# A change to a kernel

A Trainium2 kernel in Tile. Each change is traced through the code before it is run; then its result is given, and at the end why.

## The inputs

From the reference program:

~~~python
D_MODEL = 1024
BATCH = 1
SEQ = 256
DEPTH = 2
N_MIXERS = 2
N_A_LAYERS = (DEPTH + 1) // 2
N_B_LAYERS = DEPTH // 2
N_VRES = max(N_B_LAYERS - 1, 0)
D_FF = 2816
CHUNK = 128
D_SGU = 2 * D_MODEL
SGU_GROUPS = 16
SGU_GROUP_DIM = D_SGU // SGU_GROUPS
RWKV_HEAD = 64
RWKV_HEADS = D_MODEL // RWKV_HEAD
DECAY_LORA = 64
AAA_LORA = 64
MV_LORA = 32
GATE_LORA = 160
GN_EPS = 64e-5
LN_EPS = 1e-5
DN_ALPHA = (2 * DEPTH) ** 0.25
DN_BETA = (8 * DEPTH) ** -0.25
kernel_name = "hybrid_sgu_rwkv7_macaron_deepnorm"
_first_inputs = setup_inputs
_narrow_inputs = setup_inputs
~~~

The reference program's inputs, by name, type and shape:

~~~text
x: float32 [1, 256, 1024]
ln_g: float32 [2, 3, 1024]
ln_b: float32 [2, 3, 1024]
ffn_w_in: float32 [2, 2, 1024, 5632]
ffn_w_out: float32 [2, 2, 2816, 1024]
sgu_w_in: float32 [1, 1024, 4096]
sgu_b_in: float32 [1, 4096]
sgu_ln_g: float32 [1, 2048]
sgu_ln_b: float32 [1, 2048]
sgu_w_sp: float32 [1, 16, 128, 128]
sgu_b_sp: float32 [1, 16, 128]
sgu_w_out: float32 [1, 2048, 1024]
rwkv_mu: float32 [1, 6, 1024]
rwkv_w_rkv: float32 [1, 3, 1024, 1024]
rwkv_w0: float32 [1, 1024]
rwkv_w1: float32 [1, 1024, 64]
rwkv_w2: float32 [1, 64, 1024]
rwkv_a0: float32 [1, 1024]
rwkv_a1: float32 [1, 1024, 64]
rwkv_a2: float32 [1, 64, 1024]
rwkv_v0: float32 [0, 1024]
rwkv_v1: float32 [0, 1024, 32]
rwkv_v2: float32 [0, 32, 1024]
rwkv_g1: float32 [1, 1024, 160]
rwkv_g2: float32 [1, 160, 1024]
rwkv_k_k: float32 [1, 1024]
rwkv_k_a: float32 [1, 1024]
rwkv_r_k: float32 [1, 16, 64]
rwkv_gn_g: float32 [1, 1024]
rwkv_gn_b: float32 [1, 1024]
rwkv_w_o: float32 [1, 1024, 1024]
~~~

## The kernel

This version passes the check below. Parts that the changes do not touch are left out, as marked.

~~~python
import contextlib
import math
import numpy as np
import concourse.bacc as bacc
import concourse.bass as bass
import concourse.tile as tile
from concourse import mybir
from concourse.bass_utils import run_bass_kernel_spmd
F32 = mybir.dt.float32
F32R = mybir.dt.float32r
AF = mybir.ActivationFunctionType
ALU = mybir.AluOpType
AX = mybir.AxisListType
PSUM = bass.MemoryType.PSUM
# ... lines 15 to 21 stand in the diff
NB = DFF // 256
DSGU = 2048
ALPHA = 4 ** 0.25
LN_EPS = 1e-5
GN_EPS = 64e-5
KAPPA = math.exp(-0.5)
NH = 16
LOAD_AHEAD = 8
SPLIT_AHEAD = 5
NOSYNC = mybir.DependencyInfo(mybir.DependencyClass.NoSync, mybir.DependencyReason.DATA)
ONCE = {"mu", "muT", "bsp", "bspT", "wc"}
N_RAW, N_W, N_WX, N_S4 = 4, 4, 6, 22
AHEAD = 4
def consts():
    i = np.arange(P)
    same = (i[:, None] // 64) == (i[None, :] // 64)
    tri = (same & (i[:, None] <= i[None, :])).astype(np.float32)
    s, t = (i % 64)[:, None], np.arange(64)[None, :]
    mask = np.concatenate([(s < t), (s <= t)], 1).astype(np.float32)
    return {
        "c_ident": np.eye(P, dtype=np.float32),
        "c_tri": tri, "c_mask": mask,
        "c_one": np.ones((1, D), np.float32),
        "c_eye32": np.eye(32, dtype=np.float32).reshape(1, 1024),
    }
class Stream:
    def __init__(self, tc, raw, wh, wl):
        self.tc, self.nc, self.raw, self.wh, self.wl = tc, tc.nc, raw, wh, wl
        self.units, self.loaded, self.done = [], [], []
        self.last, self.shut, self.native = {}, [], set()
        self.ext, self.turn, self.top = None, 0, -1
        self.ring = [None] * (N_W + N_WX)
    def add(self, parts):
        self.units.append(parts)
        return len(self.units) - 1
    def free(self, now, v):
        shut = min((i for i in self.shut if i > now), default=1 << 30)
        n = N_W + (N_WX if self.ext and self.last[v] < shut else 0)
        for d in range(n):
            t = (self.turn + d) % n
            u = self.ring[t]
            if u is None or self.last[u] <= now:
                return t
        return None
    def load(self, now, upto=None):
        while len(self.loaded) < (upto or len(self.units)):
            v = len(self.loaded)
            o = v - N_RAW
            if o >= 0 and (len(self.done) <= o or o in self.native and self.last[o] > now):
                break
            t = self.raw.tile([P, 1024], F32, tag="raw", name=f"raw{v}")
            for view, src in self.units[v]:
                self.nc.sync.dma_start(view(t), src)
            self.loaded.append(t)
    def advance(self, now, ahead, upto=None):
# ... lines 77 to 80 left out
        while len(self.done) < min(n, self.top + 1 + ahead, len(self.loaded)):
# ... lines 82 to 94 left out
            nc.scalar.copy(h, raw)
# ... lines 96 to 100 left out
    def get(self, i):
        return self.done[i]
class Builder:
# ... lines 104 to 125 left out
    def flush(self):
# ... lines 127 to 129 left out
    def after(self, inst, other):
        self.tc.add_manual_dep(inst.ins, other.ins.name, NOSYNC, reason="slot")
    def w(self, key):
        return self.ws.get(self.uid[key])
    def run(self, first):
        for i, (_, keys, _) in enumerate(self.ops):
            for k in keys:
                if k not in self.uid:
                    self.uid[k] = self.ws.add(self.defs[k])
                    if k[0] in self.native:
                        self.ws.native.add(self.uid[k])
# ... lines 141 to 146 left out
    def s4(self, name, dt=F32, x=False):
        self.n += 1
        if x:
            return self.xpool.tile([P, 1024], dt, tag="s4x", name=f"{name}_{self.n}", bufs=2 * N_WX)
        return self.sp.tile([P, 1024], dt, tag="s4", name=f"{name}_{self.n}")
# ... lines 152 to 157 left out
    def tpb(self):
        return self.bank(self.tp, "tp", "tp")
    def accb(self):
        return self.bank(self.accp, "acc", "acc")
# ... lines 162 to 167 left out
    def split(self, h, l, src):
        self.nc.scalar.copy(h, src)
        self.nc.vector.tensor_tensor(l, src, h.bitcast(F32), op=ALU.subtract)
    def transpose8(self, src, evac, qs=(0, 1)):
        for q in qs:
            ps = self.tpb()
            for j in range(4):
                k = q * 4 + j
                self.nc.tensor.transpose(ps[:, j * P:(j + 1) * P], src[:, k * P:(k + 1) * P], self.ident)
            evac(q, ps)
    def to_cm(self, src):
# ... lines 179 to 182 left out
        self.transpose8(src, evac)
        return h, l
    def bcast(self, src, name):
        t = self.s4(name)
        self.nc.sync.dma_start(t, src.partition_broadcast(P))
# ... lines 188 to 194 left out
    def moments(self, st, eps):
# ... lines 196 to 199 left out
        nc.vector.tensor_scalar(ve, mv[:, 1:2], eps, None, op0=ALU.add)
        return mv, self.rsqrt(ve, 1)
    def affine(self, y, mv, rs, g, b, out):
        nc = self.nc
        nc.vector.scalar_tensor_tensor(y, y, mv[:, 0:1], g, op0=ALU.subtract, op1=ALU.mult)
        nc.vector.scalar_tensor_tensor(out, y, rs, b, op0=ALU.mult, op1=ALU.add)
    def layer_norm(self, acc, x, c, gb, store=None):
        nc = self.nc
        y = self.s4("y")
        st = self.small("st", [P, 2, 6])
        for n in range(2):
            s = slice(n * 512, n * 512 + 512)
            nc.vector.scalar_tensor_tensor(y[:, s], acc[n], c, x[:, s], op0=ALU.mult, op1=ALU.add)
# ... lines 213 to 215 left out
        for n in range(2):
            s = slice(n * 512, n * 512 + 512)
            self.affine(y[:, s], mv, rs, gb[0][:, s], gb[1][:, s], xn[:, s])
# ... lines 219 to 233 left out
    def def_cols(self, key, src, cols):
        v = src.rearrange("(k p) f -> p k f", p=P)
# ... lines 236 to 245 left out
    def def_rows(self, key, src):
        self.defs[key] = [(lambda t: t, src)]
    def proj_both(self, key, xs, done, between=None):
        st = {}
# ... lines 250 to 257 left out
        for i, (us, m) in enumerate((([0, 1], 0), ([0, 1], 1), ([2, 3], 0), ([2, 3], 1))):
            for fn in (between or {}).get(i, ()):
                self.op(fn)
            self.op(go(m, us), *[(key, u) for u in us])
    def proj_seq(self, key, m, xs, done, between=None):
        st = {}
# ... lines 264 to 271 left out
        for i in range(2):
            for fn in (between or {}).get(i, ()):
                self.op(fn)
            self.op(go([2 * i, 2 * i + 1]), (key, 2 * i), (key, 2 * i + 1))
    def ffn(self, i, j, S, hooks=(), store=None):
# ... lines 277 to 284 left out
        st = {"xs": [None, None], "h": {}, "hT": {}, "n": [0, 0]}
# ... lines 286 to 289 left out
        def start():
            st["acc"] = [[self.accb() for n in range(2)] for m in range(2)]
        def done(c):
            def f(m, ps):
# ... lines 294 to 298 left out
                nc.vector.tensor_tensor(hb[:, o:o + 256], hb[:, o + 256:o + 512], ps[:, 256:512], op=ALU.mult)
            return f
        def T(c):
            def f():
                ps = self.tpb()
# ... lines 304 to 324 left out
        def ln(m):
            def f():
                S["x"][m] = self.layer_norm(st["acc"][m], S["x"][m], 0.5 / ALPHA, st["gb"], store and store[m])
            return f
        def gb():
            st["gb"] = self.load_gb(i, 2 * j)
# ... lines 331 to 336 left out
        self.flush()
# ... lines 338 to 342 left out
        for c in range(2, NB):
            if c == 4:
                self.op(gb)
# ... lines 346 to 365 left out
    def sgu(self, S):
# ... lines 367 to 375 left out
        st = {"xs": [None, None], "p": {}, "pT": {}, "u": {}, "n": [0, 0], "bc": {}}
# ... lines 377 to 398 left out
        def start4():
            st["bu"] = [self.bcast(bin_[h * D:(h + 1) * D], "bu") for h in range(2)]
            st["acc"] = [[self.accb() for n in range(2)] for m in range(2)]
        def vdone(p):
            def f(m, ps):
                h, s = p // 2, slice((p % 2) * 512, (p % 2) * 512 + 512)
                v = st["v"][m][h][:, s]
                nc.vector.tensor_tensor(v, ps, st["bv"][h][:, s], op=ALU.add)
# ... lines 407 to 417 left out
        def wspT(h):
            def f():
                def evac(q, ps):
                    nc.scalar.copy(st["wT"][h][:, q * 512:q * 512 + 512], ps)
                self.transpose8(st["wsp"][h], evac)
            return f
        def bspT():
            ps = self.tpb()
# ... lines 426 to 428 left out
        def udone(p):
            def f(m, ps):
# ... lines 431 to 436 left out
                nc.vector.tensor_tensor(u, ps, st["bu"][h][:, s], op=ALU.add)
                nc.scalar.activation(u, u, AF.Gelu)
            return f
        def M(p):
            def f():
                for m in range(2):
                    ps = self.tpb()
# ... lines 444 to 448 left out
                    for i in range(4):
# ... lines 450 to 452 left out
                        nc.vector.scalar_tensor_tensor(u, ps[:, s], st["bsp"][:, g:g + 1], u,
                                                       op0=ALU.add, op1=ALU.mult)
            return f
        def T(p):
            def f():
                for m in range(2):
                    ps = self.tpb()
# ... lines 460 to 476 left out
        def ln(m):
            def f():
                S["x"][m] = self.layer_norm(st["acc"][m], S["x"][m], 1.0 / ALPHA, st["gb"])
            return f
        def gb():
            st["gb"] = self.load_gb(0, 1)
# ... lines 483 to 485 left out
        self.flush()
# ... lines 487 to 510 left out
        self.op(gb)
# ... lines 512 to 528 left out
    def rwkv(self, S):
        nc = self.nc
        a = {k[5:]: v for k, v in self.a.items() if k.startswith("rwkv_")}
        V, G, A = nc.vector, nc.gpsimd, nc.scalar
        mm = nc.tensor.matmul
        rw = lambda n, h, m: ("rw", n, h, m if {(n, 0), (n, 1)} & NATIVE else 0)
        for n in range(3):
            for h in range(2):
                for m in range(2):
                    self.def_cols(rw(n, h, m), a["w_rkv"][0, n], [h * 512])
                    if (n, m) in NATIVE:
                        self.native.add(rw(n, h, m))
        for k in range(8):
            self.def_rows(("rwo", k), a["w_o"][0, k * P:(k + 1) * P, :])
        st = {"xs": {}, "E": {}, "kk": [None, None], "kp": [None, None], "a": [None, None],
              "R": [None, None], "KB": [None] * 4, "KBT": {}, "A": {}, "VU": [None] * 4, "vb": [None, None],
# ... lines 545 to 556 left out
                st[n] = t
        def start():
            mu, w = st["mu"], st["w1a1"]
            w4 = w.rearrange("p (k i e) -> p k i e", k=8, i=2)
            ps = self.tpb()
            nc.tensor.transpose(ps[:, :48], mu, self.ident[:48, :48])
            muT = self.small("muT", [P, 48])
            V.tensor_copy(muT, ps[:, :48])
            wm = self.s4("w1a1m")
            wm4 = wm.rearrange("p (k i e) -> p k i e", k=8, i=2)
            for k in range(8):
                for i in range(2):
                    c = (3 + i) * 8 + k
                    A.activation(wm4[:, k, i, :], w4[:, k, i, :], AF.Copy, scale=muT[:, c:c + 1])
            st["mu"], st["w1a1"] = muT, (w, wm)
        def lora_g():
            st["g1"] = []
            for q in range(2):
                t = self.s4("g1")
                nc.sync.dma_start(t[:, :640].rearrange("p (k e) -> p k e", k=4),
                                  a["g1"][0, q * 512:q * 512 + 512, :].rearrange("(k p) e -> p k e", p=P))
                st["g1"].append(t)
        def lora_g2():
            t = self.s4("g2")
            nc.sync.dma_start(t, a["g2"][0, 0:P, :])
            t2 = self.s4("g2b")
            nc.sync.dma_start(t2[:32, :], a["g2"][0, P:160, :])
            st["g2"] = (t, t2)
        def params(*names):
            def f():
                for n in names:
                    src = a[n][0].rearrange("h j -> (h j)") if n == "r_k" else a[n][0]
                    st[n] = self.bcast(src, n)
            return f
        half = lambda q: slice(q * 512, q * 512 + 512)
        def cm(m, q):
            def f():
                if q == 0:
                    st["xf"][m], st["xx"][m] = self.s4("xf"), self.s4("xx")
                xf, xx = st["xf"][m], st["xx"][m]
                self.transpose8(S["x"][m], lambda q, ps: A.copy(xf[:, half(q)], ps), (q,))
                x3 = xf.rearrange("p (k t) -> p k t", k=8)
                d3 = xx.rearrange("p (k t) -> p k t", k=8)
                k = slice(q * 4, q * 4 + 4)
                V.tensor_tensor(d3[:, k, 1:P], x3[:, k, 0:P - 1], x3[:, k, 1:P], op=ALU.subtract)
                if m == 0:
                    V.tensor_scalar(d3[:, k, 0:1], x3[:, k, 0:1], -1.0, None, op0=ALU.mult)
                else:
                    p3 = st["xf"][0].rearrange("p (k t) -> p k t", k=8)
# ... lines 606 to 612 stand in the diff
                G.tensor_tensor(out[:, half(q)], out[:, half(q)], st["xf"][m][:, half(q)], op=ALU.add)
                return
            for k in range(4 * q, 4 * q + 4):
                s = slice(k * P, k * P + P)
                behind(V.scalar_tensor_tensor(out[:, s], st["xx"][m][:, s], st["mu"][:, n * 8 + k:n * 8 + k + 1],
                                              st["xf"][m][:, s], op0=ALU.mult, op1=ALU.add))
        def mix_in(n, m, q):
            def f():
                if q == 0:
                    t = st["mix", n, m] = self.s4("mix", x=True)
                    if n > 2 or (n, m) in NATIVE:
                        st["xs"][n, m] = t
                    else:
                        st["xs"][n, m] = self.s4("mh", F32R, x=True), self.s4("ml", F32R, x=True)
                t, xs = st["mix", n, m], st["xs"][n, m]
                mix(n, m, q, t)
                if isinstance(xs, tuple):
                    self.split(xs[0][:, half(q)], xs[1][:, half(q)], t[:, half(q)])
            return f
        def lora1(m):
            def f():
                ps = self.tpb()
                for i, x in enumerate((st["xf"][m], st["xx"][m])):
                    for k in range(8):
                        s = slice(k * P, k * P + P)
                        mm(ps[:, :P], lhsT=st["w1a1"][i][:, s], rhs=x[:, s], start=i + k == 0, stop=i + k == 8)
                th, ah = self.small(f"th{m}", [65, P]), self.small(f"ah{m}", [65, P])
                V.memset(th[64:65, :], 1.0)
                V.memset(ah[64:65, :], 1.0)
                A.activation(th[:64, :], ps[:64, :P], AF.Tanh)
                A.copy(ah[:64, :], ps[64:128, :P])
                st["th", m], st["ah", m] = th, ah
            return f
        def lora2(m, n, name, th):
            def f():
                if n == 0:
                    st[name, m] = self.s4(name)
                ps = self.accb()
                mm(ps, lhsT=st[th, m], rhs=st[name][:65, half(n)], start=True, stop=True)
                A.activation(st[name, m][:, half(n)], ps, AF.Sigmoid)
            return f
        def decay(m, n):
            def f():
                if n == 0:
                    st["E"][m] = [self.s4(e) for e in ("Ep", "Em", "Ex")]
                Ep, Em, Ex = st["E"][m]
                s = half(n)
                ps = self.accb()
                mm(ps, lhsT=self.tri, rhs=st["w2", m][:, s], start=True, stop=True)
                A.activation(Ep[:, s], ps, AF.Exp, scale=-KAPPA)
                A.activation(Em[:, s], ps, AF.Exp, scale=KAPPA)
            return f
        def decay_x(m):
            def f():
                Ep, Em, Ex = st["E"][m]
                for c in range(2):
                    r = c * 64
                    DX.dma_start(Ex[r + 1:r + 64, :], Ep[r:r + 63, :])
                    DX.dma_start(Ex[r:r + 1, :], a_one)
            return f
        def decay_w(m):
            def f():
                if m == 0:
                    st["wc"] = self.small("wc", [P, 4, 8])
                for c in range(2 - m):
                    ch = 2 * m + c
                    DW.dma_start(self.dW[ch:ch + 1, :], st["E"][m][0][c * 64 + 63:c * 64 + 64, :])
                    DW.dma_start(st["wc"][:, ch, :], self.dW[ch].rearrange("(k p) -> p k", p=P))
            return f
        def kdone(h):
            def f(m, ps):
                if h == 0:
                    st["kk"][m], st["kp"][m] = self.s4("kk"), self.s4("kp")
                s = slice(h * 512, h * 512 + 512)
                V.tensor_tensor(st["kk"][m][:, s], ps, st["k_k"][:, s], op=ALU.mult)
                A.copy(st["kp"][m][:, s], ps)
            return f
        heads = lambda t: t.rearrange("p (h j) -> p h j", j=64)
        per_head = lambda t, n=NH: t.unsqueeze(2).broadcast_to([P, n, 64])
        def kprep(m, h):
            def f():
                s = half(h)
                kk, kp, at = st["kk"][m][:, s], st["kp"][m][:, s], st["a2", m][:, s]
                if h == 0:
                    st["sq", m] = self.s4("sq")
                sq = st["sq", m][:, s]
                A.activation(sq, kk, AF.Square)
                ss = self.small("ss", [P, 8])
                V.tensor_reduce(ss, heads(sq), axis=AX.X, op=ALU.add)
                V.tensor_scalar(ss, ss, 1e-24, None, op0=ALU.max)
                rn = self.rsqrt(ss, 8)
                V.scalar_tensor_tensor(sq, at, -1.0, st["k_a"][:, s], op0=ALU.add, op1=ALU.mult)
                V.scalar_tensor_tensor(kp, sq, 1.0, kp, op0=ALU.add, op1=ALU.mult)
                V.tensor_tensor(heads(kk), heads(kk), per_head(rn, 8), op=ALU.mult)
                V.tensor_tensor(at, at, kk, op=ALU.mult)
            return f
        lo, hi = slice(0, 64), slice(64, 128)
        def zb(m, h):
            def f():
                s = half(h)
                Ep, Em, Ex = st["E"][m]
                st["Z", m], st["B", m] = st["kk"][m], st["a2", m]
                kk, bt = st["Z", m][:, s], st["B", m][:, s]
                V.scalar_tensor_tensor(kk, kk, -1.0, Ex[:, s], op0=ALU.mult, op1=ALU.mult)
                V.tensor_tensor(bt, bt, Em[:, s], op=ALU.mult)
            return f
        def kn(m, h):
            def f():
                st["K", m] = st["E"][m][1]
                k = st["K", m][:, half(h)]
                V.tensor_tensor(k, st["kp"][m][:, half(h)], k, op=ALU.mult)
            return f
        def kb(m):
            def f():
                kn, bn = st["K", m], st["B", m]
                k0 = self.s4("KB")
                st["KB"][2 * m] = k0
                G.dma_start(k0[lo, :], kn[lo, :])
                G.dma_start(k0[hi, :], bn[lo, :])
                if m == 0:
                    k1 = self.s4("KB")
                    st["KB"][1] = k1
                    G.dma_start(k1[hi, :], kn[hi, :])
                    G.dma_start(k1[lo, :], bn[hi, :])
            return f
        def rdone(h):
# ... lines 739 to 751 stand in the diff
                if h == 0:
                    st["vb"][m] = self.s4("vb")
                A.copy(st["vb"][m][:, h * 512:h * 512 + 512], ps)
            return f
        def vu(m, c):
            def f():
                t = st["VU"][2 * m + c] = self.s4("VU")
                r = slice(c * 64, c * 64 + 64)
                A.copy(t[r, :], st["vb"][m][r, :])
            return f
        def bonus(m, n):
            def f():
# ... lines 764 to 769 stand in the diff
        def stash(m):
            def f():
                G.dma_start(self.dX[m], S["x"][m])
            return f
        def unstash(m):
            def f():
                S["x"][m] = self.s4("x")
                nc.sync.dma_start(S["x"][m], self.dX[m])
            return f
        def cm_zr(m, z, q):
            def f():
                if z == 0 and q == 0:
                    st["ZR", m] = [self.s4("ZR", x=True) for q in range(2)]
                src = st["R"][m][0] if z else st["Z", m]
                def evac(q, ps):
                    A.copy(st["ZR", m][q].rearrange("p (b c z t) -> p b c z t", b=4, c=2, z=2)[:, :, :, z, :],
                           ps.rearrange("p (b c t) -> p b c t", b=4, c=2))
                self.transpose8(src, evac, (q,))
            return f
        def cm_kb(m, i, q):
            def f():
                if i == 1 and q == 0:
                    st["KBT", m] = [self.s4("KBT") for q in range(2)]
                def evac(q, ps):
                    t = st["KBT", m][q].rearrange("p (b x) -> p b x", b=4)
                    for c in range(2):
                        o = c * P + 64 * (c ^ i)
# ... lines 797 to 804 stand in the diff
            def f():
                if c == 0 and m == 0:
                    st["D"], st["Aof"] = self.s4("D"), self.s4("Aof")
                b0 = (m * 16 + c * 8) * 32
                D, Of = (st[k][:, b0:b0 + 256] for k in ("D", "Aof"))
                ps = self.tpb()
                for pr in range(8):
                    for e in range(2):
                        pp = slice(e * 64, e * 64 + 64)
                        o = (pr % 4) * 256 + c * P
                        ob = o + 64 * (1 - c)
                        mm(ps[pp, pr * 64:pr * 64 + 64], lhsT=st["KBT", m][pr // 4][pp, ob:ob + 64],
                           rhs=st["ZR", m][pr // 4][pp, o:o + 64], start=True, stop=True,
                           tile_position=(e * 64, e * 64))
                p3 = ps.rearrange("p (b t) -> p b t", b=8)
                for out, k in ((Of, 32), (D, 0)):
                    V.tensor_tensor(out.rearrange("p (b t) -> p b t", b=8), p3[:, :, k:k + 32],
                                    self.mask[:, k:k + 32].unsqueeze(1).broadcast_to([P, 8, 32]), op=ALU.mult)
                for e in range(2):
                    r = slice(e * 64 + 32, e * 64 + 64)
                    A.copy(D[r, :], Of[r, :])
            return f
        def scores(m, c, q):
            def f():
                ch = 2 * m + c
                if q == 0:
                    st["A"][ch] = [self.s4("A", x=m == 0) for e in range(2)]
                ps = [self.tpb() for e in range(2)]
                for i in range(4):
                    for e in range(2):
                        pp = slice(e * 64, e * 64 + 64)
                        o = i * 256 + c * P
# ... lines 837 to 843 stand in the diff
            nc.sync.dma_start(st["H"], a_eye.partition_broadcast(P))
        def inv_load():
            st["M"] = self.s4("M")
            V.transpose(st["M"].rearrange("p (s t) -> p t s", s=32), st["D"].rearrange("p (b t) -> p t b", b=32))
        def inv_step(s):
            def f():
                if s == 0:
                    st["T1"] = self.small("T1", [P, 256])
# ... lines 852 to 864 stand in the diff
                G.memset(t, 0.0)
# ... lines 866 to 872 stand in the diff
            def f():
                for blk in (1, 0):
                    for e in range(2):
# ... lines 876 to 889 stand in the diff
                        mm(ps[q0:q0 + 32, b * 32:b * 32 + 32], lhsT=st["Aof"][r0:r0 + 32, (m * 16 + b) * 32:(m * 16 + b) * 32 + 32],
                           rhs=st["G"][r0:r0 + 32, (m * 16 + b) * 32:(m * 16 + b) * 32 + 32], start=True, stop=True,
# ... lines 892 to 903 stand in the diff
                        mm(ps[d0:d0 + 32, b * 32:b * 32 + 32], lhsT=Q[q0:q0 + 32, m * 512 + b * 32:m * 512 + b * 32 + 32],
                           rhs=st["Hd"][q0:q0 + 32, (m * 16 + b) * 32:(m * 16 + b) * 32 + 32], start=True, stop=True,
                           tile_position=(q0, d0))
                for e in range(2):
                    d0 = e * 64
                    (A.copy if e else V.tensor_copy)(
                        st["Hf"][m].rearrange("p (b t) -> p b t", t=64)[d0:d0 + 32, :, 32:64],
                        ps[d0:d0 + 32, :].rearrange("p (b t) -> p b t", t=32))
            return f
        par = lambda h: slice((h % 2) * 64, (h % 2) * 64 + 64)
        col = lambda h: slice((h // 2) * 64, (h // 2) * 64 + 64)
        class Chunk:
            def __init__(c_, ch):
                c_.ch, c_.m, c_.c = ch, ch // 2, ch % 2
                c_.vh = slice(c_.c * 64, c_.c * 64 + 64)
                c_.uh = slice((1 - c_.c) * 64, (1 - c_.c) * 64 + 64)
            def zr(c_, h, z):
                pr = h // 2
                o = (pr % 4) * 256 + c_.c * P + z * 64
                return st["ZR", c_.m][pr // 4][par(h), o:o + 64]
            def at(c_, h, z, rows):
                o = (h // 2) * P + z * 64
                return st["A"][c_.ch][h % 2][rows, o:o + 64]
            def vu(c_, h, rows=slice(None)):
                return st["VU"][c_.ch][rows, h * 64:h * 64 + 64]
            def av(c_):
                ps = self.mmb()
                for h in range(NH):
                    mm(ps[par(h), col(h)], lhsT=c_.at(h, 0, c_.vh), rhs=c_.vu(h, c_.vh), start=True, stop=True,
                       tile_position=(c_.c * 64, (h % 2) * 64))
                X = c_.X = self.small("X", [P, 512])
                A.copy(X, ps)
            def x(c_):
                if c_.ch:
                    ps, S0 = self.mmb(), st["S", c_.ch]
                    for h in range(NH):
                        mm(ps[par(h), col(h)], lhsT=c_.zr(h, 0), rhs=S0[par(h), col(h)], start=True, stop=True,
                           tile_position=((h % 2) * 64, (h % 2) * 64))
                    V.tensor_tensor(c_.X, c_.X, ps, op=ALU.add)
            def rs(c_):
                if c_.c == 0:
                    st["Y"][c_.m] = [self.accb() for e in range(2)]
                if c_.ch:
                    S0 = st["S", c_.ch]
                    for h in range(NH):
                        mm(st["Y"][c_.m][h % 2][c_.vh, col(h)], lhsT=c_.zr(h, 1), rhs=S0[par(h), col(h)],
                           start=h < 2, stop=True, tile_position=((h % 2) * 64, c_.c * 64), skip_group_check=True)
            def u(c_):
                ps = self.tpb()
                for h in range(NH):
                    o = (c_.c * 8 + h // 2) * 64
                    mm(ps[par(h), col(h)], lhsT=st["Hf"][c_.m][par(h), o:o + 64], rhs=c_.X[par(h), col(h)],
                       start=True, stop=True, tile_position=((h % 2) * 64, (h % 2) * 64))
                vr = st["VU"][c_.ch].rearrange("p (b e i) -> p b e i", b=8, e=2)
                pr = ps.rearrange("p (b i) -> p b i", b=8)
                A.copy(vr[c_.uh, :, 0, :], pr[0:64])
                V.tensor_copy(vr[c_.uh, :, 1, :], pr[64:128])
            def s(c_):
                ps = self.tpb()
                for h in range(NH):
                    mm(ps[par(h), col(h)], lhsT=st["KB"][c_.ch][:, h * 64:h * 64 + 64], rhs=c_.vu(h),
                       start=True, stop=True, tile_position=(0, (h % 2) * 64))
                S1 = st["S", c_.ch + 1] = self.small("S", [P, 512])
                wc = st["wc"][:, c_.ch, :].unsqueeze(2).broadcast_to([P, 8, 64])
                s3, p3 = S1.rearrange("p (b i) -> p b i", b=8), ps.rearrange("p (b i) -> p b i", b=8)
                if c_.ch:
                    V.tensor_tensor(S1, ps, st["S", c_.ch], op=ALU.add)
                    V.tensor_tensor(s3, s3, wc, op=ALU.mult)
                else:
                    V.tensor_tensor(s3, p3, wc, op=ALU.mult)
            def y(c_):
                for h in range(NH):
                    mm(st["Y"][c_.m][h % 2][c_.vh, col(h)], lhsT=c_.at(h, 1, slice(None)), rhs=c_.vu(h),
                       start=h < 2 and c_.ch == 0, stop=True, tile_position=(0, c_.c * 64), skip_group_check=True)
        def lora_g1(m):
            def f():
                t = st["xs"][5, m]
                ps = self.tpb()
                for k in range(8):
                    mm(ps[:, :160], lhsT=t[:, k * P:k * P + P], rhs=st["g1"][k // 4][:, (k % 4) * 160:(k % 4) * 160 + 160],
                       start=k == 0, stop=k == 7)
                gs = self.small(f"gs{m}", [P, 160])
                A.activation(gs, ps[:, :160], AF.Sigmoid)
                ps = self.tpb()
# ... lines 988 to 990 left out
                A.copy(gT[:, 0:P], ps[:, 0:P])
                A.copy(gT[0:32, P:2 * P], ps[0:32, P:2 * P])
                st["gT", m] = gT
            return f
        def gate(m, n):
            def f():
# ... lines 997 to 1000 left out
                ps = self.tpb()
                mm(ps, lhsT=gT[:, 0:P], rhs=st["g2"][0][:, s], start=True, stop=False)
                mm(ps, lhsT=gT[0:32, P:2 * P], rhs=st["g2"][1][:32, s], start=False, stop=True)
                A.copy(st["g", m][:, s], ps)
            return f
        def outn(m, e):
            def f():
                if e == 0:
                    st["yc", m], st["on", m] = self.s4("yc"), self.s4("o")
                pe = lambda t: t.rearrange("p (b e j) -> p b e j", b=8, e=2)[:, :, e, :]
                Y = heads(st["Y"][m][e])
                yn, q = pe(st["yc", m]), pe(st["on", m])
                s1 = self.small("sa", [P, 8])
                V.tensor_reduce(s1, Y, axis=AX.X, op=ALU.add)
                V.tensor_scalar(s1, s1, 1.0 / 64, None, op0=ALU.mult)
                V.tensor_tensor(yn, Y, per_head(s1, 8), op=ALU.subtract)
                A.activation(q, yn, AF.Square)
                s2 = self.small("sb", [P, 8])
                V.tensor_reduce(s2, q, axis=AX.X, op=ALU.add)
                V.tensor_scalar(s2, s2, 1.0 / 64, GN_EPS, op0=ALU.mult, op1=ALU.add)
                rs = self.rsqrt(s2, 8)
                V.tensor_tensor(yn, yn, per_head(rs, 8), op=ALU.mult)
            return f
        def outg(m, n):
            def f():
                s = slice(n * 512, n * 512 + 512)
                yn = st["yc", m][:, s]
                V.tensor_tensor(yn, yn, st["gn_g"][:, s], op=ALU.mult)
                V.tensor_tensor(yn, yn, st["vb"][m][:, s], op=ALU.add)
                V.tensor_tensor(st["on", m][:, s], yn, st["g", m][:, s], op=ALU.mult)
            return f
        def out_cm(m, q):
            def f():
                if q == 0:
                    st["o"][m] = self.s4("xh", F32R), self.s4("xl", F32R)
                    st["acc", m] = [self.accb() for n in range(2)]
                h, l = st["o"][m]
                self.transpose8(st["on", m], lambda q, ps: self.split(h[:, half(q)], l[:, half(q)], ps), (q,))
            return f
        def O(k, m):
            def f():
                h, l = st["o"][m]
                wh, wl = self.w(("rwo", k))
                for n in range(2):
                    s = slice(n * 512, n * 512 + 512)
                    self.mm3(st["acc", m][n], h[:, k * P:k * P + P], l[:, k * P:k * P + P], wh[:, s], wl[:, s],
                             k == 0, k == 7)
            return f
        def ln(m):
            def f():
                S["x"][m] = self.layer_norm(st["acc", m], S["x"][m], 1.0 / ALPHA, st["gb"])
            return f
# ... lines 1053 to 1059 stand in the diff
            key = rw(n, h, m)
            us = [2 * i, 2 * i + 1]
            done = (rdone, kdone, vdone)[n](h)
            def f():
                if (key, m) not in acc:
                    acc[key, m] = self.mmb()
                self.proj(acc[key, m], m, st["xs"][n, m], key, us)
                if i == 1:
                    done(m, acc[key, m])
            return f
        for n, c in enumerate("RKV"):
            for h in range(2):
                for m in range(2):
                    for i in range(2):
                        t = f"{c}{h}{m}{i}"
                        ops[t] = proj_part(n, h, m, i)
                        keys[t] = [(rw(n, h, m), 2 * i), (rw(n, h, m), 2 * i + 1)]
        for m in range(2):
            ops.update({f"l1_{m}": lora1(m), f"dc{m}": decay_x(m), f"dw{m}": decay_w(m), f"kb{m}": kb(m), f"st{m}": stash(m),
                        f"un{m}": unstash(m), f"g1_{m}": lora_g1(m), f"ln{m}": ln(m), f"od{m}": offdiag(m),
                        f"oe{m}": offdiag2(m), f"hf{m}": inv_fill(m)})
            for i in range(2):
                t = f"{m}{i}"
                for n, c in ((0, "R"), (1, "K"), (2, "V"), (5, "G")):
                    ops[f"mix{c}" + t] = mix_in(n, m, i)
                ops.update({
                    "cm" + t: cm(m, i), "lw" + t: lora2(m, i, "w2", "th"), "la" + t: lora2(m, i, "a2", "ah"),
                    "dec" + t: decay(m, i), "kp" + t: kprep(m, i), "zb" + t: zb(m, i), "kn" + t: kn(m, i),
                    "cB" + t: cm_kb(m, 1, i), "cK" + t: cm_kb(m, 0, i), "cZ" + t: cm_zr(m, 0, i),
                    "cR" + t: cm_zr(m, 1, i), "ab" + t: ab(m, i), "vu" + t: vu(m, i), "bo" + t: bonus(m, i),
                    "oc" + t: out_cm(m, i), "ga" + t: gate(m, i), "on" + t: outn(m, i), "og" + t: outg(m, i),
                })
                for q in range(2):
                    ops[f"sc{m}{i}{q}"] = scores(m, i, q)
            for k in range(8):
                ops[f"O{k}{m}"] = O(k, m)
                keys[f"O{k}{m}"] = [("rwo", k)]
        for c in C:
            for n in ("av", "x", "rs", "u", "s", "y"):
                ops[f"{n}{c.ch}"] = getattr(c, n)
        for i in range(31):
            ops[f"i{i}"] = inv_step(i)
        for n in ("k_k", "k_a", "r_k", "gn_b", "gn_g"):
            ops["p:" + n] = params(n)
        ops.update({"iload": inv_load, "ih": inv_eye, "iout": inv_out, "hz": inv_zero, "g1": lora_g, "g2": lora_g2, "gb": gb,
                    "xw": lambda: self.extra("w")})
        def emit(started):
            if not started:
                self.op(loads)
                self.op(start)
            self.ws.shut.append(len(self.ops))
            self.op(lambda: self.extra("s"))
            for t in ORDER.split():
                if t == "flush":
                    self.flush()
                else:
                    self.op(ops[t], *keys.get(t, ()))
            self.late = ops["ln1"]
        return (loads, start), emit
def body(tc, nc, stages, **a):
    with contextlib.ExitStack() as es:
        pool = lambda name, bufs, **k: es.enter_context(tc.tile_pool(name=name, bufs=bufs, **k))
        pools = dict(
            cp=pool("cp", 1), sm=pool("sm", 3),
            wraw=pool("wraw", N_RAW), wwh=pool("wwh", N_W), wwl=pool("wwl", N_W), sp=pool("sp", N_S4),
            accp=pool("accp", 4, space=PSUM), mmp=pool("mmp", 2, space=PSUM), tp=pool("tp", 2, space=PSUM),
        )
        b = Builder(tc, a, pools)
        for n in ("ident", "tri", "mask"):
            setattr(b, n, pools["cp"].tile([P, P], F32, name=n))
        b.mhalf = pools["cp"].tile([P, 16], F32, name="mhalf")
        nc.vector.memset(b.mhalf, -0.5)
        dp = pool("dp", 1, space=DRAM)
        b.dW = dp.tile([4, 1024], F32, name="dW")
        b.dX = dp.tile([2, P, 1024], F32, name="dX")
        x = a["x"].rearrange("b (m p) d -> (b m) p d", p=P)
        o = a["out"].rearrange("b (m p) d -> (b m) p d", p=P)
        S = {"x": []}
        es.enter_context(tc.manual_schedule(engines=ENG))
        for m in range(2):
            S["x"].append(b.s4("x"))
        nc.sync.dma_start(S["x"][0][:, 0:512], x[0][:, 0:512])
        nc.sync.dma_start(b.ident, a["c_ident"])
        nc.sync.dma_start(S["x"][0][:, 512:D], x[0][:, 512:D])
        def rest():
            nc.sync.dma_start(S["x"][1], x[1])
            for n in ("tri", "mask"):
                nc.sync.dma_start(getattr(b, n), a["c_" + n])
        if "rwkv" in stages:
            hooks, emit = b.rwkv(S)
        for s, t in zip(stages, stages[1:] + type(stages)([None])):
            if s[0] == "f":
                b.ffn(int(s[1]), int(s[2]), S, hooks if t == "rwkv" else (), None if t else o)
            elif s == "sgu":
                b.sgu(S)
            else:
                emit(s != stages[0])
        b.flush()
        b.extra("w")
# ... lines 1159 to 1172 stand in the diff
NATIVE = {(0, 0), (0, 1), (2, 0), (2, 1)}
STAGES = ("f00", "sgu", "f01", "f10", "rwkv", "f11")
def kernel(**inputs):
    arrays = {k: np.asarray(v) for k, v in inputs.items()}
    arrays = {k: v for k, v in arrays.items() if v.size}
    arrays.update(consts())
    nc = bacc.Bacc("TRN2", target_bir_lowering=False, num_devices=1)
    aps = {}
    for k, v in arrays.items():
        aps[k] = nc.dram_tensor(k, list(v.shape), mybir.dt.from_np(v.dtype), kind="ExternalInput").ap()
    shape = arrays["x"].shape
    aps["out"] = nc.dram_tensor("out", list(shape), F32, kind="ExternalOutput").ap()
    with tile.TileContext(nc) as tc:
        body(tc, nc, STAGES, **aps)
    r = run_bass_kernel_spmd(nc, [arrays], core_ids=[0])
    return r.results[0]["out"]
~~~

## The check

Each version is built for the chip and then run in the instruction-level simulator with its race detector on. The run must end, and the outputs must be finite and agree with the reference within bounds. A version can fail by a data race, a semaphore race, a deadlock, NaN or inf, wrong values, a read of memory that it has not written, or a refusal by the build. The simulator fills memory that was never written with NaN and refuses most reads of bytes that still belong to an earlier tile. Tile gives a tile its slot at its first write; tiles of one tag take their slots in the order in which the code first writes them, while other ready work may be reordered; a deadlock over slots is found when the kernel is built.

## Change 1, to the kernel above

~~~diff
--- before.py
+++ after.py
@@ -15,7 +15,7 @@
 DRAM = bass.MemoryType.DRAM
 PE = mybir.EngineType.PE
 SP = mybir.EngineType.SP
-ENG = {PE, SP}
+ENG = {PE, SP, mybir.EngineType.Pool}
 P = 128
 D = 1024
 DFF = 2816
@@ -606,7 +606,7 @@
                     V.tensor_tensor(d3[:, k, 0:1], p3[:, k, P - 1:P], x3[:, k, 0:1], op=ALU.subtract)
             return f
         def mix(n, m, q, out):
-            if n == 5:
+            if n != 1:
                 k3 = lambda t: t[:, half(q)].rearrange("p (k t) -> p k t", k=4)
                 mu = st["mu"][:, n * 8 + 4 * q:n * 8 + 4 * q + 4].unsqueeze(2).broadcast_to([P, 4, P])
                 G.tensor_tensor(k3(out), k3(st["xx"][m]), mu, op=ALU.mult)
@@ -739,13 +739,14 @@
             def f(m, ps):
                 if h == 0:
                     st["R"][m] = (st["E"][m][0], self.small(f"bonus{m}", [P, NH]))
+                    st["rk", m] = self.s4("rk")
                 R, bo = st["R"][m]
-                rk = self.s4("rk")[:, 0:512]
                 s = slice(h * 512, h * 512 + 512)
+                rk = st["rk", m][:, s]
                 behind(V.tensor_tensor(R[:, s], ps, st["E"][m][0][:, s], op=ALU.mult))
-                V.tensor_tensor(rk, ps, st["kp"][m][:, s], op=ALU.mult)
-                V.tensor_tensor(rk, rk, st["r_k"][:, s], op=ALU.mult)
-                V.tensor_reduce(bo[:, h * 8:h * 8 + 8], heads(rk), axis=AX.X, op=ALU.add)
+                A.copy(rk, ps)
+                G.tensor_tensor(rk, rk, st["kp"][m][:, s], op=ALU.mult)
+                G.tensor_tensor(rk, rk, st["r_k"][:, s], op=ALU.mult)
             return f
         def vdone(h):
             def f(m, ps):
@@ -764,6 +765,7 @@
                 if n == 0:
                     st["v", m], st["vb"][m] = st["vb"][m], self.s4("vb")
                 v, vb = st["v", m][:, half(n)], st["vb"][m][:, half(n)]
+                V.tensor_reduce(st["R"][m][1][:, n * 8:n * 8 + 8], heads(st["rk", m][:, half(n)]), axis=AX.X, op=ALU.add)
                 V.tensor_tensor(heads(vb), heads(v), per_head(st["R"][m][1][:, n * 8:n * 8 + 8], 8), op=ALU.mult)
                 V.tensor_tensor(vb, vb, st["gn_b"][:, half(n)], op=ALU.add)
             return f
@@ -797,8 +799,13 @@
                         A.copy(t[:, :, o:o + 64], ps.rearrange("p (b x) -> p b x", b=4)[:, :, c * 64:c * 64 + 64])
                 self.transpose8(st["KB"[i], m], evac, (q,))
             return f
-        def masked(out, ps, mask):
+        def masked(out, ps, mask, pool=False):
             n = mask.shape[1]
+            if pool:
+                A.copy(out, ps)
+                o3 = out.rearrange("p (h t) -> p h t", t=n)
+                G.tensor_tensor(o3, o3, mask.unsqueeze(1).broadcast_to([P, 512 // n, n]), op=ALU.mult)
+                return
             behind(V.tensor_tensor(out.rearrange("p (h t) -> p h t", t=n), ps.rearrange("p (h t) -> p h t", t=n),
                                    mask.unsqueeze(1).broadcast_to([P, 512 // n, n]), op=ALU.mult))
         def ab(m, c):
@@ -837,7 +844,7 @@
                         mm(ps[e][:, i * P:i * P + P], lhsT=st["KBT", m][q][pp, o:o + P],
                            rhs=st["ZR", m][q][pp, o:o + P], start=True, stop=True, tile_position=(e * 64, 0))
                 for e in range(2):
-                    masked(st["A"][ch][e][:, q * 512:q * 512 + 512], ps[e], self.mask)
+                    masked(st["A"][ch][e][:, q * 512:q * 512 + 512], ps[e], self.mask, ch == 0)
             return f
         def inv_eye():
             st["H"] = self.s4("H")
@@ -852,13 +859,14 @@
                 M3, H3 = (st[k].rearrange("p (s t) -> p s t", s=32) for k in "MH")
                 n = 31 - s
                 hv, tv = H3[:, 0:s + 1, s + 1:32], st["T1"][:, :(s + 1) * n].rearrange("p (s t) -> p s t", t=n)
-                V.tensor_tensor(tv, H3[:, 0:s + 1, s:s + 1].broadcast_to([P, s + 1, n]),
-                                M3[:, s:s + 1, s + 1:32].broadcast_to([P, s + 1, n]), op=ALU.mult)
+                behind(V.tensor_tensor(tv, H3[:, 0:s + 1, s:s + 1].broadcast_to([P, s + 1, n]),
+                                       M3[:, s:s + 1, s + 1:32].broadcast_to([P, s + 1, n]), op=ALU.mult))
                 st["step"] = V.tensor_tensor(hv, hv, tv, op=ALU.add)
             return f
         def behind(inst):
-            if "step" in st:
+            if st.get("step"):
                 self.after(inst, st["step"])
+                st["step"] = inst
         def inv_zero():
             st["Hf"] = [self.s4("Hf", x=True) for m in range(2)]
             for t in st["Hf"]:
@@ -866,7 +874,8 @@
         def inv_out():
             H = st["H"]
             st["G"] = self.s4("G")
-            V.transpose(st["G"].rearrange("p (b s) -> p s b", b=32), H.rearrange("p (s t) -> p s t", s=32))
+            behind(V.transpose(st["G"].rearrange("p (b s) -> p s b", b=32), H.rearrange("p (s t) -> p s t", s=32)))
+            st["step"] = None
             st["Hd"] = self.s4("Hd")
             V.transpose(st["Hd"].rearrange("p (b t) -> p t b", b=32), H.rearrange("p (s t) -> p t s", s=32))
         def inv_fill(m):
@@ -876,14 +885,14 @@
                         r = slice(e * 64 + blk * 32, e * 64 + blk * 32 + 32)
                         out = st["Hf"][m].rearrange("p (b t) -> p b t", t=64)[r, :, blk * 32:blk * 32 + 32]
                         src = st["Hd"][r, m * 512:m * 512 + 512].rearrange("p (b t) -> p b t", t=32)
-                        (A.copy if e else V.tensor_copy)(out, src)
+                        G.tensor_copy(out, src)
             return f
         def offdiag(m):
             def f():
                 if m == 0:
                     st["Q"] = self.s4("Q")
                 Q = st["Q"]
-                ps = self.tpb()
+                ps = self.accb()
                 for b in range(16):
                     for e in range(2):
                         r0, q0 = e * 64, e * 64 + 32
@@ -892,12 +901,12 @@
                            tile_position=(r0, q0))
                 for e in range(2):
                     q0 = e * 64 + 32
-                    A.copy(Q[q0:q0 + 32, m * 512:m * 512 + 512], ps[q0:q0 + 32, :])
+                    (A.copy if e else V.tensor_copy)(Q[q0:q0 + 32, m * 512:m * 512 + 512], ps[q0:q0 + 32, :])
             return f
         def offdiag2(m):
             def f():
                 Q = st["Q"]
-                ps = self.tpb()
+                ps = self.accb()
                 for b in range(16):
                     for e in range(2):
                         q0, d0 = e * 64 + 32, e * 64
@@ -1053,7 +1062,7 @@
         def gb():
             st["gb"] = self.load_gb(1, 1)
         a_eye, a_one = self.a["c_eye32"][0], self.a["c_one"]
-        DX, DW = A, nc.sync
+        DX, DW = nc.sync, nc.sync
         C = [Chunk(ch) for ch in range(4)]
         ops, keys, acc = {}, {}, {}
         def proj_part(n, h, m, i):
@@ -1159,14 +1168,14 @@
         b.run(rest)
         b.ext.close()
 ORDER = """
-p:k_k cm00 cm01 l1_0 lw00 mixK00 flush mixK01 K000 K001 cm10 cm11 la00 lw01 dec00 p:k_a dec01 dc0 mixK10
-l1_1 mixV00 la01 la10 lw10 mixK11 K010 kp00 K011 lw11 zb00 kp10 K100 st0 K101 st1 kp01 dec10 zb01 cZ00 K110 cB00 dw0
-dec11 dc1 K111 zb10 la11 kp11 mixV01 V000 kn10 cB10 mixR00 mixG00 cB01 mixR01 V001 g1 zb11 ih kn11 kn00 cZ01 p:r_k
-ab00 R000 mixG01 cZ10 R001 cZ11 cB11 ab01 cR00 mixR10 ab10 ab11 iload i0 mixG10 mixG11 g1_0 i1 i2 R100 mixV10 i3 i4 cK00 sc000 i5 mixV11 i6
-cK10 V100 i7 i8 kn01 i9 V101 i10 i11 i12 i13 R101 dw1 cK01 i14 i15 i16 cR01 hz V010 i17 i18 i19 i20 i21 sc001 g1_1 i22 mixR11 i23
-V011 cK11 i24 i25 rs0 kb1 g2 i26 i27 V110 i28 i29 i30 kb0 iout V111 vu00 hf0 av0
-od0 od1 hf1 sc010 oe0 oe1 x0 sc011 u0 p:gn_b vu01 gb R010 s0 p:gn_g R011 cR10 av1 vu10 x1 R110 bo00 bo01 u1 rs1 R111
-ga00 s1 cR11 sc100 y0 vu11 sc101 y1 av2 ga01 x2 rs2 u2 sc110 un0 on00 on01 og00 y2 bo10 s2 sc111 av3 ga10 og01 x3
+p:k_k cm00 cm01 l1_0 lw00 mixK00 flush mixK01 mixV00 mixV01 K000 K001 cm10 cm11 la00 lw01 dec00 p:k_a dec01 mixK10 mixR00 mixR01
+l1_1 la01 la10 lw10 dc0 mixK11 mixV10 mixV11 mixR10 K010 kp00 mixR11 K011 lw11 zb00 mixG00 mixG01 kp10 K100 st0 K101 st1 mixG10 mixG11 kp01 dec10 zb01 cZ00 K110 cB00 dw0
+dec11 dc1 K111 zb10 la11 kp11 V000 kn10 cB10 cB01 V001 g1 zb11 ih kn11 kn00 cZ01 p:r_k
+ab00 R000 cZ10 R001 cZ11 cB11 ab01 cR00 ab10 ab11 iload i0 i1 R100 i2 i3 cK00 sc000 i4 i5
+cK10 V100 i6 i7 kn01 i8 V101 i9 i10 i11 i12 i13 i14 R101 dw1 cK01 g1_0 i15 i16 cR01 i17 i18 i19 i20 sc001 hz V010 i21 i22 i23
+V011 cK11 i24 i25 rs0 kb1 g2 i26 i27 g1_1 i28 i29 i30 iout vu00 hf0 hf1 od0 od1 av0 oe0 oe1 sc010 x0 u0 sc011 V110 kb0
+s0 V111 vu01 R010 gb av1 x1 rs1 R011 u1 cR10 p:gn_b p:gn_g R110 s1 vu10 y0 R111 sc100 y1 bo00 bo01 cR11 sc101 av2 x2 rs2 ga00 u2 vu11 ga01
+sc110 on00 on01 og00 y2 bo10 s2 un0 sc111 av3 ga10 og01 x3
 rs3 u3 ga11 bo11 y3 oc00 O00 O10 on10 on11 oc01 O20 un1 og10 O30 og11 xw O40 O50 O60 O70 oc10 ln0 oc11 O01 O11 O21
 O31 O41 O51 O61 O71
 """
~~~

### Trace

1. The diff in order.
   - `ENG` gains Pool, so GpSimd work is issued in written order beside PE and SP.
   - `mix`: every n except 1 now runs on GpSimd.
   - `rdone`: `rk` becomes a per-m `s4` tile, filled by `A.copy` and two GpSimd multiplies; the reduce moves to `bonus`.
   - `masked`: a GpSimd path for ch 0.
   - `behind`: chains `st["step"]`, and `inv_out` sets it to None.
   - `inv_fill`: GpSimd copies.
   - `offdiag`, `offdiag2`: banks from `accb` in place of `tpb`, and Q's copy is split over two engines.
   - `DX`: from ScalarE to SP.
   - `ORDER`: rewritten. This moves first writes and last reads of tags `s4` and `s4x` (12 buffers, `bufs=2 * N_WX`, N_WX = 6).

2. Engine legality of the new GpSimd operands. The Trainium skill (PSUM page) says GpSimd cannot touch PSUM. `mix` reads `xx`, `mu` and `xf`, all SBUF. `rdone` copies `ps` with ScalarE before the GpSimd multiply. `masked(..., pool=True)` does `A.copy(out, ps)` first and then multiplies `out` in SBUF. `inv_fill` copies SBUF to SBUF. All legal.

3. Who writes `st["rk", m]` before `bonus` reads it? `rdone(h)` runs at R?01 and R?11. `R011` precedes `bo00` and `R111` precedes `bo10`, so both halves exist under that name. The bonus sum `bo` is now written in `bonus` with column slice n*8, just before its read. Closed.

4. `behind` before the first step: `st.get("step")` is None, so nothing is added. From `i0` on each instruction follows the last one. After `inv_out` the value is None and later calls add nothing. `V110`, `R010` and the rest come after `iout`; no edge points backward. Closed.

5. `offdiag` on `accb`: accp has 4 banks. Y[0] takes two at `rs0`, since `c_.c == 0`. `od0` and `od1` take the other two, `oe0` and `oe1` reuse them after the evacuations. Y[1] comes at `rs2`, later. These banks suffice.

6. Now tag `s4x`, run by hand. Members are `mix`, `mh`, `ml`, `ZR`, `Hf`, and `A` where `self.s4("A", x=m == 0)`, thus ch 0 and ch 1.
   - Early: K0 takes mix, mh, ml (3); V0 makes 4. K1's three and R0 follow after K0's mix is split and released: mh0, ml0, V0, mixK1, mh1, ml1, R0 = 7. V1 and R1 follow with mixK1 released after `mixK11`: 8.
   - `K011` releases mh0 and ml0. G0 and G1: V0, mh1, ml1, R0, V1, R1, G0, G1 = 8. `cZ00` adds one ZR: 9. `K111` releases mh1 and ml1: 7. `cZ01`, `cZ10` and `cZ11` add one each: 10.
   - `sc000` adds A[0] for e = 0, 1: 12. Exactly full.

7. Middle trip, `hz`. `g1_0` has released G0, leaving 11. The two Hf need 13. The first takes the twelfth slot; the second `G.memset(t, 0.0)` waits for a release. V0's last read is `V011`, and PE reaches it after `V010` only. Neither needs a GpSimd instruction written after the memset: V0 was mixed long before. PE passes `V011`, V0's slot goes to Hf[1], and Pool continues. This wait ends, so the older code's tight count here is also harmless.

8. Last trip, `sc010`. The line reads `... g1_1 i28 i29 i30 iout vu00 hf0 hf1 od0 od1 av0 oe0 oe1 sc010 x0 u0 sc011 V110 kb0`, then `s0 V111 vu01 R010`. Released by then: G0, G1, V0. Still live:
   - V1, read by `V110` and `V111`, both later: 1
   - R0, read by `R010` and `R011`, later: 1
   - R1, read by `R110` and `R111`, later: 1
   - ZR of m = 0 and m = 1: 4
   - A[0], read by `y0`: 2
   - Hf[0] and Hf[1], read by `u0` onward: 2
   
   That is 11. A[1] needs two more: 13 against 12. In the old order `V110` and `V111` both stood before `sc010`, so V1 was gone and the sum was exactly 12. The move of `V110` and `V111` behind `sc011` uses up that one slot.

9. Does the wait for A[1][1] end, as the one at `hz` did? `sc010` holds two banks from `tpb`, the pool `tp` with 2 buffers. `masked` for e = 0 writes A[1][0] in slot twelve and releases its bank. `masked` for e = 1 is the first write of A[1][1] and has no slot, so ps[1] stays unread and its bank stays occupied. Candidates to release an `s4x` slot are V1 (`V111`), R0 (`R011`), R1 (`R111`), A[0] (`y0`), ZR and Hf. All are PE reads behind `sc011` in written order, and PE is in `ENG`.

10. Can PE pass `sc011`? `x0` does nothing for ch 0. `u0` takes one `tpb` bank: the free one, released again by its copies into VU. `sc011` then asks for two: `ps = [self.tpb() for e in range(2)]`, and its loop `for i in range(4): for e in range(2)` alternates between them, so both must be held at the same time. Only one is free; the other still contains the unread `sc010` scores for e = 1. Whichever bank is handed out first, the second is missing. The lines of `bank` are left out, but the pool is declared with 2 buffers. `V110` uses `mmb`, yet it stands behind `sc011`.

11. The cycle: the e = 1 mask of `sc010` waits for a slot of `s4x`; the earliest release is `V111` on PE; `V111` waits behind `sc011`; `sc011` waits for the `tp` bank which that mask must empty. VectorE being free to reorder does not help, since the mask lacks its destination.

12. Remaining places, briefly. `DX` on SP places the `Ex` loads in SP order behind earlier loads; `dc0` needs Ep from `dec01`, written before it, with no edge to a later SP instruction visible. `A.copy` into `out` and the GpSimd multiply are dependent through the tile.

13. Weighing: the engine and data-flow edits close. The slot count at `sc010` does not, and it holds on every schedule because PE order is fixed and tag order is written order. The forecast is a deadlock over `s4x` slots with the `tp` banks, found while the kernel is built.

Verdict before the run: it deadlocks (chance of passing: 5 in 100).

### Result

The version passed the check. It also gave the right result on a Trainium2 chip.

## Why change 1 passed

A near version deadlocked:

~~~text
DeadlockException: Deadlock detected!
Tile raw280_6854 (needed by I-6855, InstDMACopy from kernel.py::74) is waiting for a slot of tag 'raw' of pool 'wraw' (bufs=4); all of that tag's slots are held by raw276_6587, raw277_6589, raw278_6620, raw279_6622.
Tile A_205_6805 (needed by I-6817, InstTensorTensor from kernel.py::809) is waiting for a slot of tag 's4x' of pool 'exts' (bufs=12); all of that tag's slots are held by A_192_6428, A_193_6429, A_204_6804, Hf_194_6562, Hf_195_6563, ZR_175_6139, ZR_176_6140, ZR_188_6297, ZR_189_6298, mix_164_5991, mix_165_5996, mix_171_6115.
[cut]
~~~

From that version to this one:

~~~diff
--- before.py
+++ after.py
@@ -1174,6 +1174,6 @@
 ab00 R000 cZ10 R001 cZ11 cB11 ab01 cR00 ab10 ab11 iload i0 i1 R100 i2 i3 cK00 sc000 i4 i5
 cK10 V100 i6 i7 kn01 i8 V101 i9 i10 i11 i12 i13 i14 R101 dw1 cK01 g1_0 i15 i16 cR01 i17 i18 i19 i20 sc001 hz V010 i21 i22 i23
-V011 cK11 i24 i25 rs0 kb1 g2 i26 i27 V110 i28 i29 i30 iout vu00 hf0 hf1 od0 od1 av0 oe0 oe1 sc010 x0 u0 sc011 V111 kb0
-s0 g1_1 vu01 R010 gb av1 x1 rs1 R011 u1 cR10 p:gn_b p:gn_g R110 s1 vu10 y0 R111 sc100 y1 bo00 bo01 sc101 av2 cR11 x2 rs2 ga00 u2 vu11 ga01
+V011 cK11 i24 i25 rs0 kb1 g2 i26 i27 g1_1 i28 i29 i30 iout vu00 hf0 hf1 od0 od1 av0 oe0 oe1 sc010 x0 u0 sc011 V110 kb0
+s0 V111 vu01 R010 gb av1 x1 rs1 R011 u1 cR10 p:gn_b p:gn_g R110 s1 vu10 y0 R111 sc100 y1 bo00 bo01 cR11 sc101 av2 x2 rs2 ga00 u2 vu11 ga01
 sc110 on00 on01 og00 y2 bo10 s2 un0 sc111 av3 ga10 og01 x3
 rs3 u3 ga11 bo11 y3 oc00 O00 O10 on10 on11 oc01 O20 un1 og10 O30 og11 xw O40 O50 O60 O70 oc10 ln0 oc11 O01 O11 O21
~~~

The tightest place is tag `s4x`, 12 buffers, at `sc010`. Task names come from `t = f"{c}{h}{m}{i}"`, where `proj_part(n, h, m, i)` makes the second digit m. So `mixV0` is last read at `V101`, `mixR0` at `R101`, and G0 at `g1_0`, all before `hz`. In this version `g1_1` follows `i27`, so G1 is released before `sc010`.

The live tiles there are `mixV1`, `mixR1`, four ZR, two A of chunk 0 and two Hf, which is 10. The two A of chunk 1 make exactly 12. The other full point, `sc000`, also counts 12: V0, V1, R0, R1, G0, G1, four ZR and two A.

The near version has `g1_1` after `s0`, behind `sc010` and `sc011`. Its message lists 12 holders: A_192, A_193, A_204, two Hf, four ZR and three mix tiles, likely V1, R1 and G1. `A_205` is the thirteenth. The releases of those three are PE reads written behind `sc011`, which likely cannot get its two `tp` banks while one still holds the unmasked scores. The `raw` wait is likely a consequence. The message gives the wait and its twelve holders; the last readers and the count come from the code.

The trace in hindsight. Step 8 went wrong: "R0, read by `R010` and `R011`, later: 1". It took the second digit as h and the first as m without checking `t = f"{c}{h}{m}{i}"`. `R010` is h = 0, m = 1 and reads `mixR1`; R0 was finished at `R101`. The live count is 10, so 12 fit and the cycle of steps 9 to 11 does not start. That cycle matches the near version, where G1 is also live.

The same misreading is in step 6 (`K011` releasing mh0 and ml0; it is `K101`, with a peak of 9 at G0) and step 7 (V0 ending at `V011`, 11 live). At `hz` 9 are live and Hf makes 11, with no wait. Step 8's 12 for the old order is 11, since G1, V1 and R0 were all gone there. In step 3, `bo00` and `bo01` rest on `R001` and `R101`, still earlier in `ORDER`; the conclusion stands. Step 5 puts Y[0]'s banks at `rs0`, but `rs` writes nothing for chunk 0 (`if c_.ch:`), so Y[0] takes its banks at its first write, in `rs1`, after `oe1`; the banks still suffice.

To carry over. When a reordered task list moves last reads past new first writes of one pool tag, decode each task name from the line that builds it, then count the live tiles of that tag at each first write.
